# A change to a kernel

A Trainium2 kernel in raw Bass for eight cores. Each change is traced through the code before it is run; then its result is given, and at the end why.

## The inputs

From the reference program:

~~~python
D_MODEL = 1024
BATCH = 4
SEQ = 4096
DEPTH = 1
HEAD_DIM = 64
MIX_WIDTH = D_MODEL
A_WIDTH = MIX_WIDTH // 2
B_WIDTH = MIX_WIDTH - A_WIDTH
A_HEADS = A_WIDTH // HEAD_DIM
B_Q_HEADS = B_WIDTH // HEAD_DIM
B_KV_HEADS = 2
B_KV_WIDTH = B_KV_HEADS * HEAD_DIM
IN_WIDTH = 3 * A_WIDTH + B_WIDTH + 2 * B_KV_WIDTH
A_CONFIGS = ((128, 1), (512, 4), (2048, 16))
A_BLOCK = 64
B_HALF_WINDOW = 128
B_BLOCK = 128
N_GROUPS = 4
EXPERTS_PER_GROUP = 8
N_EXPERTS = N_GROUPS * EXPERTS_PER_GROUP
TOP_K = 2
D_EXPERT = D_MODEL // 2
PLE_DIM = 256
EPS = 1e-6
NEG = -1e30
kernel_name = "hybrid_dilated_swa_hiermoe_encoder"
def setup_inputs(seed: int = 0) -> dict:
    key = jax.random.key(seed)
    ks = jax.random.split(key, 20)
    f32 = jnp.float32
    def nrm(k, shape, scale):
        return jax.random.normal(k, shape, f32) * scale
    def gain(k, shape):
        return 1.0 + 0.05 * jax.random.normal(k, shape, f32)
    return {
        "x": nrm(ks[0], (BATCH, SEQ, D_MODEL), 1.0),
        "p": nrm(ks[1], (DEPTH, BATCH, SEQ, PLE_DIM), 1.0),
        "g_mix": gain(ks[2], (DEPTH, D_MODEL)),
        "w_in": nrm(ks[3], (DEPTH, D_MODEL, IN_WIDTH), D_MODEL ** -0.5),
        "sink": nrm(ks[4], (DEPTH, B_Q_HEADS), 0.5),
        "g_grp_a": gain(ks[5], (DEPTH, A_WIDTH)),
        "g_grp_b": gain(ks[6], (DEPTH, B_WIDTH)),
        "w_out": nrm(ks[7], (DEPTH, MIX_WIDTH, D_MODEL), MIX_WIDTH ** -0.5),
        "g_ffn": gain(ks[8], (DEPTH, D_MODEL)),
        "w_router_group": nrm(ks[9], (DEPTH, D_MODEL, N_GROUPS), D_MODEL ** -0.5),
        "b_router_group": nrm(ks[10], (DEPTH, N_GROUPS), 0.01),
        "w_router_expert": nrm(ks[11], (DEPTH, D_MODEL, N_EXPERTS), D_MODEL ** -0.5),
        "b_router_expert": nrm(ks[12], (DEPTH, N_EXPERTS), 0.01),
        "w_expert_gate": nrm(ks[13], (DEPTH, N_EXPERTS, D_MODEL, D_EXPERT), D_MODEL ** -0.5),
        "w_expert_up": nrm(ks[14], (DEPTH, N_EXPERTS, D_MODEL, D_EXPERT), D_MODEL ** -0.5),
        "w_expert_down": nrm(ks[15], (DEPTH, N_EXPERTS, D_EXPERT, D_MODEL), D_EXPERT ** -0.5),
        "g_ple": gain(ks[16], (DEPTH, D_MODEL)),
        "w_ple_gate": nrm(ks[17], (DEPTH, D_MODEL, D_MODEL), D_MODEL ** -0.5),
        "w_ple_proj": nrm(ks[18], (DEPTH, PLE_DIM, D_MODEL), PLE_DIM ** -0.5),
        "g_final": gain(ks[19], (D_MODEL,)),
    }
~~~

## The kernel

This version passes the check below. Parts that the changes do not touch are left out, as marked.

~~~python
import os
from contextlib import ExitStack
import numpy as np
import concourse.bass as bass
import concourse.mybir as mybir
from concourse.bass_utils import run_bass_kernel_spmd
F32 = mybir.dt.float32
BF16 = mybir.dt.bfloat16
I32 = mybir.dt.int32
U8 = mybir.dt.uint8
AF = mybir.ActivationFunctionType
ALU = mybir.AluOpType
AX = mybir.AxisListType
NTOK = 2048
NLOC = 3072
EPS = 1e-6
ARENA = 209920
NEXP = 32
CAP = 192
HC = CAP // 2
NRD = -(-NTOK // CAP) - 1
class Buf:
    __slots__ = ("name", "w", "r")
    def __init__(self, name):
        self.name = name
        self.w = None
        self.r = {}
class Sched:
    ENG = ("pe", "act", "dve", "pool", "sp")
    def __init__(self, nc, stack, tag=""):
# ... lines 31 to 42 left out
        for e in ("pe", "act", "dve", "pool"):
            self.sems[e] = stack.enter_context(nc.semaphore("s_" + tag + e))
# ... lines 45 to 67 left out
    def _deps(reads, writes):
        toks = []
        for b in reads:
            toks.append(b.w)
        for b in writes:
            toks.append(b.w)
            for k, v in b.r.items():
                toks.append((k, v))
        return toks
    def op(self, eng, fn, reads=(), writes=()):
        if self.hold is not None:
            self.hold.append(lambda: self.op(eng, fn, reads, writes))
            return
        waits = self._need(eng, self._deps(reads, writes))
        self.cnt[eng] += 1
        tok = (eng, self.cnt[eng])
        self.prog.append((eng, waits, fn, tok, 1))
        for b in reads:
            if b.r.get(eng, 0) < tok[1]:
                b.r[eng] = tok[1]
        for b in writes:
            b.w = tok
            b.r = {}
        return tok
    def dma(self, q, fn, reads=(), writes=(), sem=None):
        if self.hold is not None:
            self.hold.append(lambda: self.dma(q, fn, reads, writes, sem))
            return
        if sem is None:
            sem = "d_" + (writes[0].name if writes else reads[0].name)
        if sem not in self.sems:
            self.sems[sem] = self.stack.enter_context(self.nc.semaphore(self.tag + sem))
            self.cnt[sem] = 0
        waits = self._need(q, self._deps(reads, writes))
        self.cnt[sem] += 16
        tok = (sem, self.cnt[sem])
        self.prog.append((q, waits, fn, tok, 16))
        for b in reads:
            if b.r.get(sem, 0) < tok[1]:
                b.r[sem] = tok[1]
        for b in writes:
            b.w = tok
            b.r = {}
        return tok
    def here(self, eng, fn, reads=()):
        waits = self._need(eng, self._deps(reads, ()))
        self.prog.append((eng, waits, fn, None, 0))
    def barrier(self, skip=()):
        toks = [(k, v) for k, v in self.cnt.items() if v > 0 and k not in skip]
        for e in self.ENG:
            waits = self._need(e, toks)
            if waits:
                self.prog.append((e, waits, None, None, 0))
    def fence_marks(self):
        for k, v in self.cnt.items():
            if k in self.must and v > 0:
                self.must[k].add(v)
    def fence(self):
        for e in self.ENG:
            for k, v in self.cnt.items():
                if v > 0:
                    self.eng(e).wait_ge(self.sems[k], self.level(k, v))
    def eng(self, e):
        nc = self.nc
        return {"pe": nc.tensor, "act": nc.scalar, "dve": nc.vector, "pool": nc.gpsimd, "sp": nc.sync}[e]
    def level(self, k, v):
        if k not in self.must:
            return v
        while v not in self.rank[k]:
            v += 1
        return self.rank[k][v]
    def emit(self):
        for k, vals in self.must.items():
            for v in sorted(vals):
                if v not in self.rank[k] and v > self.last[k]:
                    self.done[k] += 1
                    self.rank[k][v] = self.done[k]
            self.last[k] = self.cnt[k]
        for eng, waits, fn, tok, inc in self.prog:
            eo = self.eng(eng)
            for k, v in waits:
                eo.wait_ge(self.sems[k], self.level(k, v))
            if fn is None:
                continue
            ins = fn(eo)
            if tok is None:
                continue
            k, v = tok
            if k in self.must:
                if v in self.rank[k]:
                    ins.then_inc(self.sems[k], 1)
            else:
                ins.then_inc(self.sems[k], inc)
        self.prog = []
class Arena:
    def __init__(self, nc, nbytes):
        self.t = nc.alloc_sbuf_tensor("arena", [128, nbytes], U8)
        self.n = nbytes
        self.top = 0
    def alloc(self, free, dtype):
        es = 4 if dtype in (F32, I32) else 2
        n = es
        for s in free:
            n *= s
        off = (self.top + 63) // 64 * 64
        assert off + n <= self.n, ("arena overflow", off + n, self.n)
        self.top = off + n
        v = self.t[:, off:off + n].bitcast(dtype)
        if len(free) == 2:
            v = v.rearrange("p (a b) -> p a b", a=free[0])
        elif len(free) == 3:
            v = v.rearrange("p (a b c) -> p a b c", a=free[0], b=free[1])
        return v
def build_nc():
    nc = bass.Bass("TRN2", target_bir_lowering=False)
    def din(name, shape):
        return nc.dram_tensor(name, list(shape), F32, kind="ExternalInput").ap()
# ... lines 185 to 202 left out
    y = nc.dram_tensor("y", [NTOK, 1024], F32, kind="ExternalOutput").ap()
    h2d = nc.dram_tensor("h2d", [NTOK, 1024], BF16).ap()
    y2 = nc.dram_tensor("y2", [2 * NTOK, 1024], F32).ap()
    wsd = nc.dram_tensor("wsd", [4, 128, 4, 2], F32).ap()
    ohd = nc.dram_tensor("ohd", [8, 128, 128], F32).ap()
    wbf = nc.dram_tensor("wbf", [NEXP, 128, 12288], BF16).ap()
    with ExitStack() as stack:
        S = Sched(nc, stack)
        A = Arena(nc, ARENA)
        ps = nc.alloc_psum_tensor("ps", [128, 8, 512], F32)
        b_ps = [Buf("ps%d" % i) for i in range(8)]
        def psb(i):
            return ps[:, i, :]
        def psb16(i):
            return ps[:, i, :].bitcast(BF16)
        early_off = A.top
# ... lines 219 to 223 left out
        before = A.alloc((128,), BF16)
        every = A.alloc((128,), BF16)
        junk4 = A.alloc((1024,), BF16)
        early_end = A.top
        ident_f = A.alloc((128,), F32)
        ident_b = A.alloc((128,), BF16)
        gT = A.alloc((32,), F32)
        esink = A.alloc((8,), F32)
        st4 = A.alloc((6, 16), F32)
        b_junk4 = Buf("junk4")
        b_stm = [Buf("stm%d" % t) for t in range(16)]
        b_st4 = [Buf("st4_%d" % t) for t in range(16)]
# ... lines 236 to 256 left out
        b_ident, b_gall, b_gT, b_wr, b_rbias, b_esink, b_gfin = [Buf(n) for n in
            ("ident", "gall", "gT", "wr", "rbias", "esink", "gfin")]
# ... lines 259 to 309 left out
        TAB_OFF = ARENA - 12288
        XHI_OFF = ARENA - 24576
        keep = A.top
        A.top = TAB_OFF
        TA = A.alloc((12, 256), BF16)
        TB = A.alloc((8, 384), BF16)
        A.top = keep
        b_tab = Buf("tab")
        CFG = ((128, 1), (512, 4), (2048, 16))
        def rstd_ops(ssq, tmp, out, n, bufs):
            S.op("dve", lambda e: e.tensor_scalar(out=tmp, in0=ssq, scalar1=1.0 / n, scalar2=EPS,
                                                  op0=ALU.mult, op1=ALU.add), reads=bufs, writes=bufs)
            S.op("act", lambda e: e.activation(out=tmp, in_=tmp, func=AF.Sqrt), reads=bufs, writes=bufs)
            S.op("dve", lambda e: e.reciprocal(out=out, in_=tmp), reads=bufs, writes=bufs)
        R1 = A.alloc((65536 // 2,), BF16)
        QT_A = R1[:, 0:8192].rearrange("p (a b) -> p a b", a=4)
        KT_A = R1[:, 8192:8192 + 12288].rearrange("p (a b) -> p a b", a=4)
        VT_A = R1[:, 20480:20480 + 12288].rearrange("p (a b) -> p a b", a=4)
# ... lines 328 to 330 left out
        QT_B = A.alloc((4, 2048), BF16)
        KT_B = A.alloc((2, 2176), BF16)
        VT_B = A.alloc((2176,), BF16)
# ... lines 334 to 370 left out
        def load_wblk(bi):
            S.dma("pool", lambda e, bi=bi: e.dma_start(
                out=wblk[bi % 2], in_=w_in[:, 768 * bi:768 * (bi + 1)].rearrange("(k p) c -> p k c", p=128)),
                writes=[b_wblk[bi % 2]])
        b_cast = {ei: Buf("cast%d" % ei) for ei in range(1, NEXP) if ei == 1 or ei % 4 != 1}
        def cast_expert(ei, after=()):
            for j in range(3):
                S.dma("pool", lambda e, j=j: e.dma_start(
                    out=wbf[ei, :, 4096 * j:4096 * (j + 1)], in_=wexp[ei, :, 4096 * j:4096 * (j + 1)],
                    max_dma_last_dim=8192), reads=list(after) if j == 0 else [], sem="d_cast%d" % ei)
            b_cast[ei].w = ("d_cast%d" % ei, S.cnt["d_cast%d" % ei])
# ... lines 382 to 406 left out
        def evac(out_ap, in_ap, reads, writes):
            evac_rr[0] += 1
            if evac_rr[0] % 2 == 0:
                S.op("act", lambda e: e.copy(out=out_ap, in_=in_ap), reads=reads, writes=writes)
            else:
                S.op("dve", lambda e: e.tensor_copy(out=out_ap, in_=in_ap), reads=reads, writes=writes)
        pbank = [2]
        def proj_fm(wb, lhs_fn, dst, dbuf, tok_blocks):
            for (t0, n) in tok_blocks:
                pb = pbank[0]
                pbank[0] = 2 + (pbank[0] - 2 + 1) % 6
                for k in range(8):
                    S.op("pe", lambda e, k=k, pb=pb, t0=t0, n=n: e.matmul(
                        psb(pb)[:, 0:n], lhsT=lhs_fn(k), rhs=hT[:, k, t0:t0 + n], start=(k == 0), stop=(k == 7)),
                        reads=[wb, b_hT[t0 // 512]], writes=[b_ps[pb]])
                evac(dst[:, t0:t0 + n], psb(pb)[:, 0:n], [b_ps[pb]], [dbuf])
# ... lines 423 to 446 left out
        S.barrier(skip=casts)
        S.emit()
        A.top = r3_off
# ... lines 450 to 453 left out
        NPT = 10
        PT = [A.alloc((2, 512), BF16) for _ in range(NPT)]
# ... lines 456 to 464 left out
        OT_BANKS = (4, 5)
        EP_BANKS = (6, 7)
        rot = {"st": 0, "pt": 0, "ot": 0, "ep": 0}
        def next_ep():
            rot["ep"] += 1
            return EP_BANKS[rot["ep"] % 2]
# ... lines 471 to 547 left out
        def v_batch(src_buf, grp, vi):
            bk = next_ep()
            for s_, (tidx, nk, src) in enumerate(grp):
                S.op("pe", lambda e, s_=s_, nk=nk, src=src: e.transpose(
                    out=psb16(bk)[0:nk, 128 * s_:128 * (s_ + 1)], in_=src, identity=ident_b),
                    reads=[src_buf, b_ident], writes=[b_ps[bk]])
            t0, n = grp[0][0], len(grp)
            nk = grp[0][1]
            S.op("dve", lambda e: e.tensor_copy(
                out=Vc[vi][0:nk, t0:t0 + n, :, 0:64],
                in_=psb16(bk)[0:nk, 0:128 * n].rearrange("p (t h c) -> p t h c", t=n, h=2)),
                reads=[b_ps[bk]], writes=[b_Vc[vi]])
        def dil(ap2, d):
            return ap2.rearrange("p (u d) -> p d u", d=d)
        groups = []
        for jj in range(4):
            for c, (_, d) in enumerate(CFG):
                N = NTOK // d // 128
# ... lines 566 to 578 left out
                def reg(c0, w, r, j, q0, bo, nk=128, qd=qd, kd=kd):
                    return (c0, w, lambda e_: kd[64 * e_:64 * e_ + 64, r, 128 * j:128 * j + nk],
                            lambda e_: qd[64 * e_:64 * e_ + 64, r, q0:q0 + w], bo)
                def vt(r, j, vid=vid, vi=vi):
                    return lambda e_, nk: Vc[vi][0:nk, vid(r, j), e_, :]
                def unit(regs, nk=128, tabs=tabs):
                    return {"regs": regs, "nk": nk, "tab": tabs, "Kb": b_KA, "Qb": b_QA, "pv": []}
                def pvs(mm, dst, src, c=c, vi=vi):
                    return {"mm": mm, "dst": dst, "src": src, "add": c > 0, "Vb": b_Vc[vi]}
# ... lines 588 to 633 left out
            def breg(c0, w, j, q0, bo, hp=hp, g=g):
                return (c0, w, lambda e_: KT_B[64 * e_:64 * e_ + 64, g, 128 * j:128 * j + 128],
                        lambda e_: QT_B[64 * e_:64 * e_ + 64, hp, q0:q0 + w], bo)
            def vt(j, vi=vi, g=g):
                return lambda e_, nk: Vc[vi][0:nk, j, g, :]
# ... lines 639 to 671 left out
        A.top = r1_off + 40960
        wout_b = A.alloc((8, 1024), BF16)
        gffn = A.alloc((1024,), F32)
        A.top = keep
# ... lines 676 to 709 left out
        S.barrier(skip=casts)
        S.emit()
        def pipeline(n, stages):
            ns = len(stages)
            for i in range(n + ns - 1):
                for s_, f_ in enumerate(stages):
                    t_ = i - s_
                    if 0 <= t_ < n:
                        f_(t_)
        A.top = XHI_OFF
        x1hi = A.alloc((6, 1024), F32)
        X1 = [x1lo[:, t, :] for t in range(10)] + [x1hi[:, t, :] for t in range(6)]
        A.top = after_o
# ... lines 723 to 732 left out
        A.top = r1_off + 61440
        Ot = [A.alloc((4, CAP), F32)]
        assert A.top <= r1_off + 65536
        A.top = r2_off + 24576
        Ot.append(A.alloc((4, CAP), F32))
        OHT = A.alloc((2, 128), F32)
# ... lines 739 to 745 left out
        b_x1 = [[Buf("x1_%d_%d" % (t, hf)) for hf in range(2)] for t in range(16)]
# ... lines 747 to 749 left out
        NSLOT = 4
        W_OFF = [r2_off, r1_off + 40960, r2_off + 24576, r2_off + 2 * 24576]
# ... lines 752 to 763 left out
        def load_expert(ei, js=(0, 1, 2)):
            s_ = ei % NSLOT
            al = olap.pop(s_, [])
            for j in js:
                if ei in b_cast:
                    S.dma("sp", lambda e, j=j: e.dma_start(
                        out=wslot[s_][:, 4096 * j:4096 * (j + 1)], in_=wbf[ei, :, 4096 * j:4096 * (j + 1)]),
                        reads=[b_cast[ei]], writes=[b_w[s_][j]] + (al if j == 0 else []), sem="h_w%d_%d" % (s_, j))
                    continue
                S.dma("pool", lambda e, j=j: e.dma_start(
                    out=wslot[s_][:, 4096 * j:4096 * (j + 1)], in_=wexp[ei, :, 4096 * j:4096 * (j + 1)],
                    max_dma_last_dim=8192), writes=[b_w[s_][j]] + (al if j == 0 else []))
# ... lines 776 to 810 left out
        def a3_s2(t):
            s = t % 3
            for hf in range(2):
                ob = 2 + (2 * t + hf) % 3
                S.op("dve", lambda e, hf=hf, ob=ob: e.tensor_tensor(
                    out=X1[t][:, 512 * hf:512 * (hf + 1)], in0=xs3[s][:, 512 * hf:512 * (hf + 1)],
                    in1=psb(ob), op=ALU.add),
                    reads=[b_xs3[s], b_ps[ob]], writes=[b_x1[t][hf]])
            S.op("act", lambda e: e.activation(out=junk4, in_=X1[t], func=AF.Square,
                                               accum_out=stm[:, 0, t:t + 1]),
                 reads=b_x1[t], writes=[b_junk4, b_stm[t]])
        def m1_r(t):
            S.op("dve", lambda e: e.tensor_scalar(out=stm[:, 1, t:t + 1], in0=stm[:, 0, t:t + 1], scalar1=1.0 / 1024,
                                                  scalar2=EPS, op0=ALU.mult, op1=ALU.add),
                 reads=[b_stm[t]], writes=[b_stm[t]])
            S.op("act", lambda e: e.activation(out=stm[:, 1, t:t + 1], in_=stm[:, 1, t:t + 1], func=AF.Sqrt),
                 reads=[b_stm[t]], writes=[b_stm[t]])
# ... lines 828 to 861 left out
        def pump(n):
            for _ in range(min(n, len(drip))):
                drip.pop(0)()
        o_ = [0]
        def carve(n):
            v = rt[:, o_[0]:o_[0] + n]
            o_[0] += n
            return v
        def r3(v):
            return v.rearrange("p (t e) -> p t e", t=4)
# ... lines 872 to 885 left out
        def bc3(v, n):
            return v.unsqueeze(2).to_broadcast([128, 4, n])
# ... lines 888 to 905 left out
        def list_end(T, bps, bi):
            T.op("dve", lambda e: e.tensor_copy(out=lid[0:HC], in_=lists[:, :, 0, :]), reads=[bps], writes=[bi])
            T.op("dve", lambda e: e.tensor_scalar(out=lnull[0:HC], in0=lid[0:HC], scalar1=0.5, scalar2=1048576.0,
                                                  op0=ALU.is_lt, op1=ALU.mult), reads=[bi], writes=[bi])
            T.op("dve", lambda e: e.scalar_tensor_tensor(out=lid[0:HC], in0=lid[0:HC], scalar=-1.0, in1=lnull[0:HC],
                                                         op0=ALU.add, op1=ALU.add), reads=[bi], writes=[bi])
            T.op("dve", lambda e: e.tensor_copy(out=dsti[0:HC], in_=lid[0:HC]), reads=[bi], writes=[bi])
            T.op("dve", lambda e: e.tensor_single_scalar(out=toki[0:HC], in_=dsti[0:HC], scalar=1,
                                                         op=ALU.arith_shift_right), reads=[bi], writes=[bi])
            T.op("dve", lambda e: e.tensor_copy(out=wall[0:HC], in_=lists[:, :, 1, :]), reads=[bps, bi], writes=[bi])
        def route(g):
            def D(fn, extra_r=(), extra_w=()):
                S.op("dve", fn, reads=[b_rt] + list(extra_r), writes=[b_rt] + list(extra_w))
            def first_max(vals, vmax, pr, n, oh):
                D(lambda e: e.reduce_max(out=vmax, in_=vals, axis=AX.X))
                D(lambda e: e.tensor_tensor(out=oh, in0=vals, in1=bc3(vmax, n), op=ALU.is_equal))
                D(lambda e: e.tensor_tensor(out=oh, in0=oh, in1=pr.unsqueeze(1).to_broadcast([128, 4, n]),
                                            op=ALU.mult), [b_rc])
                D(lambda e: e.reduce_max(out=mx, in_=oh, axis=AX.X))
                D(lambda e: e.tensor_tensor(out=oh, in0=oh, in1=bc3(mx, n), op=ALU.is_equal))
# ... lines 926 to 944 left out
            S.op("dve", lambda e: e.tensor_tensor(out=mb.rearrange("p t e -> p (t e)"), in0=OHT[:, 0, :],
                                                  in1=OHT[:, 1, :], op=ALU.add), reads=[b_OHT], writes=[b_mb])
            for c in range(2):
                S.dma("sp", lambda e, c=c: e.dma_start(out=ohd[2 * g + c], in_=OHT[:, c, :]), reads=[b_OHT],
# ... lines 949 to 953 left out
            for i, (lh, rh, t0) in enumerate(pp):
                out_ = pos[:, 32 * t0:128] if i == 0 else pos[:, 32 * t0:128].rearrange("p (t e) -> p t e", e=32)
                S.op("pe", lambda e, lh=lh, rh=rh, out_=out_, i=i: e.matmul(
                    out_, lhsT=lh, rhs=rh, start=(i == 0), stop=(i == len(pp) - 1)),
                    reads=[b_mb, b_mrun, b_rc], writes=[b_ps[5]])
            D(lambda e: e.tensor_reduce(out=msum, in_=mb.rearrange("p t e -> p e t"), axis=AX.X, op=ALU.add), [b_mb])
            D(lambda e: e.tensor_tensor(out=mrun, in0=mrun, in1=msum, op=ALU.add), [b_mrun], [b_mrun])
            D(lambda e: e.reduce_sum(out=gsum, in_=gsh, axis=AX.X))
            D(lambda e: e.tensor_scalar(out=den_, in0=ex, scalar1=1.0, scalar2=None, op0=ALU.add))
            D(lambda e: e.tensor_tensor(out=den_, in0=den_, in1=gsum, op=ALU.mult))
            D(lambda e: e.reciprocal(out=w01[:, :, 0], in_=den_))
            D(lambda e: e.tensor_tensor(out=w01[:, :, 1], in0=w01[:, :, 0], in1=ex, op=ALU.mult))
            pos4 = pos.rearrange("p (t e) -> p t e", t=4)
            tm3 = tmp.rearrange("p t g e -> p t (g e)")
            for c in range(2):
                D(lambda e, c=c: e.tensor_tensor(out=tm3, in0=pos4, in1=OHT[:, c, :].rearrange("p (t e) -> p t e", t=4),
                                                 op=ALU.mult), [b_ps[5], b_OHT])
                D(lambda e, c=c: e.reduce_sum(out=posx[:, 4 * g:4 * g + 4, c], in_=tm3, axis=AX.X), (), [b_pos])
            S.dma("sp", lambda e: e.dma_start(out=wsd[g], in_=w01), reads=[b_rt], writes=[b_ohd], sem="d_ohd")
            for c in range(2):
                list_part(S, g, c, OHT[:, c, :], (b_O, b_OHT, b_R, b_ps[1], b_pos), w01[:, :, c])
            if g == 3:
                list_end(S, b_ps[1], b_idx)
                load_expert(1)
                tot = psb(5)[:, 320:352]
                S.op("pe", lambda e: e.matmul(tot, lhsT=every, rhs=mrun, start=True, stop=True),
                     reads=[b_mrun, b_rc], writes=[b_ps[5]])
                D(lambda e: e.reduce_max(out=nmax, in_=tot, axis=AX.X), [b_ps[5]])
                D(lambda e: e.tensor_tensor(out=rct, in0=nmax.to_broadcast([128, NRD]), in1=thr, op=ALU.is_gt), [b_rc])
                D(lambda e: e.reduce_sum(out=nrf, in_=rct, axis=AX.X))
                D(lambda e: e.tensor_scalar(out=nround, in0=nrf, scalar1=1.0, scalar2=None, op0=ALU.add), (),
                  [b_nround])
        def pipeline_back(n, stages):
            ns = len(stages)
            for i in range(n + ns - 1):
                for s_ in range(ns - 1, -1, -1):
                    if 0 <= i - s_ < n:
                        stages[s_](i - s_)
                    if s_ < 3:
                        pump(8)
            pump(len(drip))
        pipeline_back(16, [a3_s0, a3_s1, a3_s2, m1_r, m1_s0, m1_s1])
        A.top = moe_off
        NX, NY = 3, 4
# ... lines 998 to 1000 left out
        hid = [A.alloc((4, CAP), BF16)]
        assert A.top <= XHI_OFF, A.top
        A.top = early_off
        sg = [A.alloc((2, CAP), F32) for _ in range(2)]
        hid.append(A.alloc((4, CAP), BF16))
        assert A.top <= early_end
        b_xtok = [[Buf("xtok%d_%d" % (i, j)) for j in range(2)] for i in range(NX)]
        b_hT = [Buf("hT0"), Buf("hT1")]
# ... lines 1009 to 1011 left out
        b_y2 = [Buf("y2_%d" % i) for i in range(NY)]
        moe_al = b_mixT + b_mixn + b_h2 + b_h2f + [b_rt, b_mb, b_mbx, b_R, b_junk4]
        class Stage:
            def __init__(self, T, bufs):
                self.T = T
                self.n = 0
                self.ps, self.w, self.xt, self.ht, self.hd, self.sgb, self.yo, self.yd = bufs
            def load_x(self, i, tok, xin, al=()):
                s = i % NX
                for j in range(2):
                    self.T.dma("pool", lambda e, j=j: e.indirect_dma_start(
                        out=xtok[s][0:HC, j, :], out_offset=None, in_=h2d,
                        in_offset=bass.IndirectOffsetOnAxis(ap=tok(j), axis=0),
                        bounds_check=bnd_tok, oob_is_err=False),
                        reads=xin, writes=[self.xt[s][j]] + (list(al) if j == 0 else []))
            def turn_x(self, i):
                s = i % 2
                for k in range(8):
                    for j in range(2):
                        c0 = (k % 4) * CAP + HC * j
                        self.T.op("pe", lambda e, k=k, j=j, c0=c0: e.transpose(
                            out=psb16(k // 4)[:, c0:c0 + HC], in_=xtok[i % NX][0:HC, j, 128 * k:128 * (k + 1)],
                            identity=ident_b[0:HC, 0:HC]), reads=[self.xt[i % NX][j]], writes=[self.ps[k // 4]])
                for hh in range(2):
                    src = psb16(hh)[:, 0:4 * CAP].rearrange("p (k t) -> p k t", k=4)
                    dst = hT_e[s][:, 4 * hh:4 * hh + 4, :]
                    if hh:
                        self.T.op("act", lambda e, src=src, dst=dst: e.copy(out=dst, in_=src),
                                  reads=[self.ps[hh]], writes=[self.ht[s]])
                    else:
                        self.T.op("dve", lambda e, src=src, dst=dst: e.tensor_copy(out=dst, in_=src),
                                  reads=[self.ps[hh]], writes=[self.ht[s]])
            def up(self, i, sl):
                s = i % 2
                for fp in range(2):
                    gb, ub = 2 + 2 * fp, 3 + 2 * fp
                    for (bk, wt, j) in ((gb, wg_b, 0), (ub, wu_b, 1)):
                        for f in (2 * fp, 2 * fp + 1):
                            c0 = CAP * (f % 2)
                            for k in range(8):
                                self.T.op("pe", lambda e, k=k, f=f, bk=bk, wt=wt, c0=c0: e.matmul(
                                    psb(bk)[:, c0:c0 + CAP], lhsT=wt[sl][:, k, 128 * f:128 * (f + 1)],
                                    rhs=hT_e[s][:, k, :], start=(k == 0), stop=(k == 7)),
                                    reads=[self.w[sl][j], self.ht[s]], writes=[self.ps[bk]])
                    self.T.op("act", lambda e, gb=gb, fp=fp: e.activation(
                        out=sg[fp].rearrange("p a b -> p (a b)"), in_=psb(gb)[:, 0:2 * CAP], func=AF.Silu),
                        reads=[self.ps[gb]], writes=[self.sgb[fp]])
                    self.T.op("dve", lambda e, ub=ub, fp=fp: e.tensor_tensor(
                        out=hid[s][:, 2 * fp:2 * fp + 2, :], in0=sg[fp],
                        in1=psb(ub)[:, 0:2 * CAP].rearrange("p (a b) -> p a b", a=2), op=ALU.mult),
                        reads=[self.sgb[fp], self.ps[ub]], writes=[self.hd[s]])
            def down(self, i, sl, wt, dst, xin):
                s = i % 2
                for j in range(2):
                    yi = (2 * i + j) % NY
                    for hf in range(2):
                        bk = 6 + hf
                        for f in range(4):
                            self.T.op("pe", lambda e, f=f, j=j, hf=hf, bk=bk: e.matmul(
                                psb(bk)[0:HC, :], lhsT=hid[s][:, f, HC * j:HC * (j + 1)],
                                rhs=wd_b[sl][:, f, 512 * hf:512 * (hf + 1)], start=(f == 0), stop=(f == 3)),
                                reads=[self.hd[s], self.w[sl][2]], writes=[self.ps[bk]])
                        if hf:
                            self.T.op("act", lambda e, j=j, hf=hf, bk=bk, yi=yi: e.activation(
                                out=yo[yi][0:HC, 512 * hf:512 * (hf + 1)], in_=psb(bk)[0:HC, :], func=AF.Copy,
                                scale=wt(j)), reads=[self.ps[bk]] + xin, writes=[self.yo[yi]])
                        else:
                            self.T.op("dve", lambda e, j=j, hf=hf, bk=bk, yi=yi: e.tensor_scalar(
                                out=yo[yi][0:HC, 512 * hf:512 * (hf + 1)], in0=psb(bk)[0:HC, :],
                                scalar1=wt(j), scalar2=None, op0=ALU.mult),
                                reads=[self.ps[bk]] + xin, writes=[self.yo[yi]])
                    self.T.dma("pool", lambda e, j=j, yi=yi: e.indirect_dma_start(
                        out=y2, out_offset=bass.IndirectOffsetOnAxis(ap=dst(j), axis=0),
                        in_=yo[yi][0:HC, :], in_offset=None, bounds_check=bnd_dst, oob_is_err=False),
                        reads=[self.yo[yi]] + xin, writes=[self.yd[yi]])
        def col(v, ei):
            return lambda j: v[0:HC, j, ei:ei + 1]
        M = Stage(S, (b_ps, b_w, b_xtok, b_hT, b_hid, b_sg, b_yo, b_y2))
        for i in range(NX):
            S.op("dve" if i < 2 else "pool", lambda e, i=i: e.memset(xtok[i], 0.0),
                 writes=b_xtok[i] + (moe_al if i in (0, 2) else []))
        for i in range(NX - 1):
            M.load_x(i, col(toki, i), [b_idx] + b_h2d)
        load_expert(2)
        load_expert(3)
        M.turn_x(0)
        A.top = W_OFF[0]
        wpg_b = A.alloc((8, 1024), BF16)
        gfin = A.alloc((1024,), F32)
        gple = A.alloc((1024,), F32)
        assert A.top <= W_OFF[0] + 24576
        A.top = W_OFF[1]
        wpp_b = A.alloc((2, 1024), BF16)
        pbf = A.alloc((16, 256), BF16)
        pT = [A.alloc((2, 128), BF16) for _ in range(2)]
        xn4 = [A.alloc((1024,), BF16) for _ in range(2)]
        hT3 = [A.alloc((8, 128), BF16) for _ in range(2)]
        assert A.top <= W_OFF[1] + 24576
        A.top = W_OFF[2]
        yt = [A.alloc((1024,), F32) for _ in range(3)]
        sgm = [A.alloc((512,), F32) for _ in range(2)]
        assert A.top <= XHI_OFF
        b_wpg, b_wpp, b_gple, b_pbf = Buf("wpg"), Buf("wpp"), Buf("gple"), Buf("pbf")
        b_pT = [Buf("pT0"), Buf("pT1")]
        b_yg = [Buf("yg%d" % t) for t in range(16)]
        b_xn4 = [Buf("xn4_0"), Buf("xn4_1")]
        b_hT3 = [Buf("hT3_0"), Buf("hT3_1")]
        b_sgm = [Buf("sgm0"), Buf("sgm1")]
        b_yt = [Buf("yt%d" % i) for i in range(3)]
        b_st4f = [Buf("st4f%d" % t) for t in range(16)]
        part = []
        for ei in range(NEXP):
            M.up(ei, ei % NSLOT)
            if ei + 1 < NEXP:
                M.turn_x(ei + 1)
            if ei + NX - 1 < NEXP:
                M.load_x(ei + NX - 1, col(toki, ei + NX - 1), [b_idx])
            M.down(ei, ei % NSLOT, col(wall, ei), col(dsti, ei), [b_idx])
            nx = ei + NSLOT
            if nx < NEXP and nx in b_cast:
                load_expert(nx)
            elif nx < NEXP:
                part = [(nx, (j,)) for j in range(3)]
            if part:
                load_expert(*part.pop(0))
            if ei == NEXP - 3:
                S.dma("pool", lambda e: e.dma_start(out=wpg_b, in_=w_pg.rearrange("(k p) c -> p k c", p=128)),
                      writes=[b_wpg] + b_w[0])
                S.dma("sp", lambda e: e.dma_start(out=gfin, in_=g_final.partition_broadcast(128)),
                      writes=[b_gfin] + b_w[0])
                S.dma("sp", lambda e: e.dma_start(out=gple, in_=g_ple.partition_broadcast(128)), writes=[b_gple])
            if ei == NEXP - 2:
                S.dma("pool", lambda e: e.dma_start(out=pbf, in_=pl.rearrange("(t p) c -> p t c", p=128)),
                      writes=[b_pbf] + b_w[1])
                S.dma("pool", lambda e: e.dma_start(out=wpp_b, in_=w_pp.rearrange("(k p) c -> p k c", p=128)),
                      writes=[b_wpp])
        for en in S.ENG:
            S.here(en, None, reads=[b_nround, b_ohd])
        S.fence_marks()
        S.emit()
        rounds = nc.values_load(nround[0:1, 0:1], min_val=1, max_val=NRD + 1,
                                skip_runtime_bounds_check_because="counts of 2048 pairs give at most NRD + 1 rounds")
        A.top = W_OFF[2]
        Ot[:] = [A.alloc((4, CAP), F32) for _ in range(2)]
        OH2 = A.alloc((2, 128), F32)
        Rt = A.alloc((4, 2, 64), F32)
        w2 = A.alloc((4, 2), F32)
        cix = A.alloc((2,), I32)
        cid = A.alloc((2,), I32)
        cw = A.alloc((2,), F32)
        assert A.top <= W_OFF[3]
        with nc.If(rounds > 1):
            S.fence()
            L_T = Sched(nc, stack, "l_")
            def clear(T):
                T.barrier()
                T.emit()
                nums = sorted(h.num for h in T.sems.values())
                assert nums[-1] - nums[0] == len(nums) - 1
                nc.all_engine_barrier(sems_to_clear=range(nums[0], nums[-1] + 1))
            nc.all_engine_barrier()
            with nc.Fori(1, rounds) as _:
                q_O = [Buf("qO0"), Buf("qO1")]
                q_H, q_R, q_P, q_p, q_i, q_w = [Buf("q%d" % i) for i in range(6)]
                L_T.op("dve", lambda e: e.tensor_scalar(out=posx, in0=posx, scalar1=-float(CAP), scalar2=None,
                                                        op0=ALU.add), writes=[q_p])
                for g in range(4):
                    L_T.dma("sp", lambda e, g=g: e.dma_start(out=OH2, in_=ohd[2 * g:2 * g + 2].rearrange("c p e -> p c e")),
# ... lines 1180 to 1186 left out
                O_T = Sched(nc, stack, "o_")
                with nc.Fori(0, NEXP) as ex_:
# ... lines 1189 to 1193 left out
                    O = Stage(O_T, [ob_ps, ob_w * 4, ob_x] + ob)
                    for j in range(3):
                        O_T.dma("pool", lambda e, j=j: e.dma_start(
                            out=wslot[3][:, 4096 * j:4096 * (j + 1)],
                            in_=wexp[bass.ds(ex_, 1), :, 4096 * j:4096 * (j + 1)].rearrange("o p f -> (o p) f"),
                            max_dma_last_dim=8192), writes=[ob_w[0][j]])
                    for dst, src in ((cix, toki), (cid, dsti), (cw, wall)):
                        O_T.dma("sp", lambda e, dst=dst, src=src: e.dma_start(
                            out=dst[0:HC, :].unsqueeze(2), in_=src[0:HC, :, bass.ds(ex_, 1)], allow_slow_non_contiguous=True), writes=[ob_c])
                    one = lambda v: lambda j: v[0:HC, j:j + 1]
                    O.load_x(0, one(cix), [ob_c])
                    O.turn_x(0)
                    O.up(0, 3)
                    O.down(0, 3, one(cw), one(cid), [ob_c])
                    clear(O_T)
            nc.all_engine_barrier()
        nc.end_ifs()
        def p_g(t, c):
            S.dma("pool", lambda e: e.indirect_dma_start(
                out=X1[t], out_offset=None, in_=y2, in_offset=bass.IndirectOffsetOnAxis(ap=yrow[:, t, c:c + 1], axis=0),
                bounds_check=bnd_dst, oob_is_err=False, compute_op=ALU.add),
                reads=b_y2, writes=[b_yg[t]] + b_x1[t])
        for i in range(16 + 3):
            if i < 16:
                p_g(i, 0)
            if i >= 3:
                p_g(i - 3, 1)
        def p_c(t):
            S.op("act", lambda e: e.activation(out=junk4, in_=X1[t], func=AF.Square,
                                               accum_out=st4[:, 0, t:t + 1]),
                 reads=b_x1[t], writes=[b_junk4, b_st4[t]])
            if t % 4 == 3:
                sl_ = slice(t - 3, t + 1)
                rstd_ops(st4[:, 0, sl_], st4[:, 1, sl_], st4[:, 2, sl_], 1024, b_st4[sl_])
        def p_n(t):
            s = t % 2
            S.op("dve", lambda e: e.scalar_tensor_tensor(
                out=xn4[s], in0=X1[t], scalar=st4[:, 2, t:t + 1], in1=gple, op0=ALU.mult, op1=ALU.mult),
                reads=b_x1[t] + [b_st4[t], b_gple], writes=[b_xn4[s]])
        def p_t(t):
            s = t % 2
            for k in range(8):
                S.op("pe", lambda e, k=k: e.transpose(
                    out=psb16(0)[:, 128 * k:128 * (k + 1)], in_=xn4[s][:, 128 * k:128 * (k + 1)],
                    identity=ident_b), reads=[b_xn4[s], b_ident], writes=[b_ps[0]])
            for c in range(2):
                S.op("pe", lambda e, c=c: e.transpose(
                    out=psb16(1)[:, 128 * c:128 * (c + 1)], in_=pbf[:, t, 128 * c:128 * (c + 1)],
                    identity=ident_b), reads=[b_pbf, b_ident], writes=[b_ps[1]])
        def p_e(t):
            s = t % 2
            S.op("act", lambda e: e.copy(out=hT3[s], in_=psb16(0).rearrange("p (k t) -> p k t", k=8)),
                 reads=[b_ps[0]], writes=[b_hT3[s]])
            S.op("act", lambda e: e.copy(
                out=pT[s], in_=psb16(1)[:, 0:256].rearrange("p (c t) -> p c t", c=2)),
                reads=[b_ps[1]], writes=[b_pT[s]])
        def p_m(t):
            s = t % 2
            for hf in range(2):
                gbk = 2 + 2 * s + hf
                for k in range(8):
                    S.op("pe", lambda e, k=k, hf=hf, gbk=gbk: e.matmul(
                        psb(gbk), lhsT=hT3[s][:, k, :], rhs=wpg_b[:, k, 512 * hf:512 * (hf + 1)],
                        start=(k == 0), stop=(k == 7)),
                        reads=[b_hT3[s], b_wpg], writes=[b_ps[gbk]])
        def p_q(t):
            s = t % 2
            for hf in range(2):
                pbk = 6 + hf
                for c in range(2):
                    S.op("pe", lambda e, c=c, hf=hf, pbk=pbk: e.matmul(
                        psb(pbk), lhsT=pT[s][:, c, :], rhs=wpp_b[:, c, 512 * hf:512 * (hf + 1)],
                        start=(c == 0), stop=(c == 1)),
                        reads=[b_pT[s], b_wpp], writes=[b_ps[pbk]])
        def p_a(t):
            s = t % 2
            for hf in range(2):
                gbk = 2 + 2 * s + hf
                S.op("act", lambda e, hf=hf, gbk=gbk: e.activation(out=sgm[hf], in_=psb(gbk), func=AF.Sigmoid),
                     reads=[b_ps[gbk]], writes=[b_sgm[hf]])
        def p_d(t):
            for hf in range(2):
                S.op("dve", lambda e, hf=hf: e.tensor_tensor(out=sgm[hf], in0=sgm[hf], in1=psb(6 + hf), op=ALU.mult),
                     reads=[b_sgm[hf], b_ps[6 + hf]], writes=[b_sgm[hf]])
            for hf in range(2):
                S.op("dve", lambda e, hf=hf: e.tensor_tensor(
                    out=X1[t][:, 512 * hf:512 * (hf + 1)], in0=X1[t][:, 512 * hf:512 * (hf + 1)],
                    in1=sgm[hf], op=ALU.add), reads=[b_sgm[hf], b_x1[t][hf]], writes=[b_x1[t][hf]])
        def p_f(t):
            S.op("act", lambda e: e.activation(out=junk4, in_=X1[t], func=AF.Square,
                                               accum_out=st4[:, 3, t:t + 1]),
                 reads=b_x1[t], writes=[b_junk4, b_st4f[t]])
        def p_r(t):
            if t % 4 == 3:
                sl_ = slice(t - 3, t + 1)
                rstd_ops(st4[:, 3, sl_], st4[:, 4, sl_], st4[:, 5, sl_], 1024, b_st4f[sl_])
        def p_y(t):
            s = t % 3
            S.op("dve", lambda e: e.scalar_tensor_tensor(
                out=yt[s], in0=X1[t], scalar=st4[:, 5, t:t + 1], in1=gfin, op0=ALU.mult, op1=ALU.mult),
                reads=b_x1[t] + [b_st4f[t], b_gfin], writes=[b_yt[s]])
            S.dma("sp", lambda e: e.dma_start(out=y[128 * t:128 * (t + 1), :], in_=yt[s]),
                  reads=[b_yt[s]], sem="d_y%d" % s)
        order = ((p_e, 6), (p_a, 7), (p_m, 6), (p_t, 5), (p_d, 7), (p_q, 6), (p_n, 4), (p_c, 0), (p_f, 8), (p_y, 12), (p_r, 8))
        for i in range(16 + 12):
            for f_, lag_ in order:
                if 0 <= i - lag_ < 16:
                    f_(i - lag_)
        S.barrier()
        S.emit()
    return nc
_NC_CACHE = {}
def _get_nc():
    if "nc" not in _NC_CACHE:
        _NC_CACHE["nc"] = build_nc()
    return _NC_CACHE["nc"]
def kernel(x, p, g_mix, w_in, sink, g_grp_a, g_grp_b, w_out, g_ffn,
           w_router_group, b_router_group, w_router_expert, b_router_expert,
           w_expert_gate, w_expert_up, w_expert_down, g_ple, w_ple_gate, w_ple_proj,
           g_final):
    f = lambda a: np.ascontiguousarray(np.asarray(a, dtype=np.float32))
    x = f(x)
    p = f(p)
    wexp = np.empty((NEXP, 128, 12288), np.float32)
    wexp[:, :, 0:4096] = f(w_expert_gate[0]).reshape(NEXP, 8, 128, 512).transpose(0, 2, 1, 3).reshape(NEXP, 128, 4096)
    wexp[:, :, 4096:8192] = f(w_expert_up[0]).reshape(NEXP, 8, 128, 512).transpose(0, 2, 1, 3).reshape(NEXP, 128, 4096)
    wexp[:, :, 8192:] = f(w_expert_down[0]).reshape(NEXP, 4, 128, 1024).transpose(0, 2, 1, 3).reshape(NEXP, 128, 4096)
    shared = {
# ... lines 1322 to 1331 left out
        b, hf = c // 2, c % 2
# ... lines 1333 to 1346 left out
        b, hf = c // 2, c % 2
# ... lines 1348 to 1354 left out
~~~

## The check

Each version is built for the chip and then run in the instruction-level simulator with its race detector on. The run must end, and the outputs must be finite and agree with the reference within bounds. A version can fail by a data race, a semaphore race, a deadlock, NaN or inf, wrong values, a read of memory that it has not written, or a refusal by the build. The simulator fills memory that was never written with NaN and refuses most reads of bytes that still belong to an earlier tile. The race detector takes semaphore waits and drains, with what follows from them, as order. Queue order serves between TensorE's matmuls and transposes, except in the row-tile case below; on another engine it does not order a compute instruction's write after an earlier compute instruction's read, whatever the distance. It also counts as data races, when nothing orders them, two engines on one PSUM bank and 32-partition quadrant, reads included; two matmuls from different row tiles of one tiling mode into one bank and quadrant; and two Pool instructions in which different Q7 cores both read or both write the same 16 partitions, the cores being counted from each operand's start partition. A wait on an engine's compute instruction covers its earlier compute instructions. Most reads of SBUF or PSUM bytes last written under another tensor's name are refused, padding included.

## Change 1, to the kernel above

~~~diff
--- before.py
+++ after.py
@@ -1103,20 +1103,26 @@
         A.top = W_OFF[1]
         wpp_b = A.alloc((2, 1024), BF16)
         pbf = A.alloc((16, 256), BF16)
-        pT = [A.alloc((2, 128), BF16) for _ in range(2)]
+        pT = A.alloc((32, 128), BF16)
+        yt = [A.alloc((1024,), F32)]
+        assert A.top <= W_OFF[1] + 24576
+        A.top = W_OFF[2]
+        yt += [A.alloc((1024,), F32) for _ in range(2)]
+        FL = 4
+        ss, ry, ru = [A.alloc((16 + FL, 2), F32) for _ in range(3)]
+        b_ss = [Buf("ss%d" % i) for i in range(16 + FL)]
+        junk5 = A.alloc((1024,), BF16)
         xn4 = [A.alloc((1024,), BF16) for _ in range(2)]
         hT3 = [A.alloc((8, 128), BF16) for _ in range(2)]
-        assert A.top <= W_OFF[1] + 24576
-        A.top = W_OFF[2]
-        yt = [A.alloc((1024,), F32) for _ in range(3)]
         sgm = [A.alloc((512,), F32) for _ in range(2)]
         assert A.top <= XHI_OFF
         b_wpg, b_wpp, b_gple, b_pbf = Buf("wpg"), Buf("wpp"), Buf("gple"), Buf("pbf")
-        b_pT = [Buf("pT0"), Buf("pT1")]
+        b_pT = Buf("pT")
         b_yg = [Buf("yg%d" % t) for t in range(16)]
         b_xn4 = [Buf("xn4_0"), Buf("xn4_1")]
         b_hT3 = [Buf("hT3_0"), Buf("hT3_1")]
         b_sgm = [Buf("sgm0"), Buf("sgm1")]
+        b_junk5 = Buf("junk5")
         b_yt = [Buf("yt%d" % i) for i in range(3)]
         b_st4f = [Buf("st4f%d" % t) for t in range(16)]
         part = []
@@ -1213,40 +1219,52 @@
                 out=X1[t], out_offset=None, in_=y2, in_offset=bass.IndirectOffsetOnAxis(ap=yrow[:, t, c:c + 1], axis=0),
                 bounds_check=bnd_dst, oob_is_err=False, compute_op=ALU.add),
                 reads=b_y2, writes=[b_yg[t]] + b_x1[t])
-        for i in range(16 + 3):
-            if i < 16:
-                p_g(i, 0)
-            if i >= 3:
-                p_g(i - 3, 1)
+        for t in range(19):
+            if t < 16:
+                p_g(t, 0)
+            if t >= 3:
+                p_g(t - 3, 1)
+        for q in range(4):
+            for i in range(8):
+                S.op("pe", lambda e, i=i, q=q: e.transpose(
+                    out=psb16(q % 2)[:, 128 * i:128 * (i + 1)], in_=pbf[:, 4 * q + i // 2, 128 * (i % 2):128 * (i % 2 + 1)],
+                    identity=ident_b), reads=[b_pbf, b_ident], writes=[b_ps[q % 2]])
+            S.op("act", lambda e, q=q: e.copy(out=pT[:, 8 * q:8 * q + 8, :],
+                                         in_=psb16(q % 2).rearrange("p (c t) -> p c t", c=8)),
+                 reads=[b_ps[q % 2]], writes=[b_pT])
+        S.op("pool", lambda e: e.memset(ss, 1.0), writes=b_ss)
         def p_c(t):
-            S.op("act", lambda e: e.activation(out=junk4, in_=X1[t], func=AF.Square,
-                                               accum_out=st4[:, 0, t:t + 1]),
-                 reads=b_x1[t], writes=[b_junk4, b_st4[t]])
-            if t % 4 == 3:
-                sl_ = slice(t - 3, t + 1)
-                rstd_ops(st4[:, 0, sl_], st4[:, 1, sl_], st4[:, 2, sl_], 1024, b_st4[sl_])
+            S.op("act", lambda e: e.activation(out=junk5, in_=X1[t], func=AF.Square, scale=1.0 / 32,
+                                               accum_out=ss[:, t, 0:1]),
+                 reads=b_x1[t], writes=[b_junk5, b_ss[t]])
+        def p_s(i):
+            b = [b_ss[i]]
+            x, y0, u = ss[:, i, :], ry[:, i, :], ru[:, i, :]
+            S.op("dve", lambda e: e.tensor_scalar(out=x, in0=x, scalar1=EPS, scalar2=None, op0=ALU.add), reads=b, writes=b)
+            S.op("dve", lambda e: e.tensor_single_scalar(out=u.bitcast(I32), in_=x.bitcast(I32), scalar=1,
+                                                         op=ALU.arith_shift_right), reads=b, writes=b)
+            S.op("dve", lambda e: e.tensor_scalar(out=y0.bitcast(I32), in0=u.bitcast(I32), scalar1=-1.0,
+                                                  scalar2=1597463007.0, op0=ALU.mult, op1=ALU.add), reads=b, writes=b)
+            for _ in range(3):
+                S.op("pool", lambda e: e.tensor_tensor(out=u, in0=y0, in1=y0, op=ALU.mult), reads=b, writes=b)
+                S.op("pool", lambda e: e.tensor_tensor(out=u, in0=u, in1=x, op=ALU.mult), reads=b, writes=b)
+                S.op("pool", lambda e: e.tensor_scalar(out=u, in0=u, scalar1=-0.5, scalar2=1.5, op0=ALU.mult,
+                                                       op1=ALU.add), reads=b, writes=b)
+                S.op("pool", lambda e: e.tensor_tensor(out=y0, in0=y0, in1=u, op=ALU.mult), reads=b, writes=b)
         def p_n(t):
             s = t % 2
-            S.op("dve", lambda e: e.scalar_tensor_tensor(
-                out=xn4[s], in0=X1[t], scalar=st4[:, 2, t:t + 1], in1=gple, op0=ALU.mult, op1=ALU.mult),
-                reads=b_x1[t] + [b_st4[t], b_gple], writes=[b_xn4[s]])
+            S.op("dve", lambda e: e.tensor_tensor(out=xn4[s], in0=X1[t], in1=gple, op=ALU.mult),
+                 reads=b_x1[t] + [b_gple], writes=[b_xn4[s]])
         def p_t(t):
             s = t % 2
             for k in range(8):
                 S.op("pe", lambda e, k=k: e.transpose(
-                    out=psb16(0)[:, 128 * k:128 * (k + 1)], in_=xn4[s][:, 128 * k:128 * (k + 1)],
-                    identity=ident_b), reads=[b_xn4[s], b_ident], writes=[b_ps[0]])
-            for c in range(2):
-                S.op("pe", lambda e, c=c: e.transpose(
-                    out=psb16(1)[:, 128 * c:128 * (c + 1)], in_=pbf[:, t, 128 * c:128 * (c + 1)],
-                    identity=ident_b), reads=[b_pbf, b_ident], writes=[b_ps[1]])
+                    out=psb16(s)[:, 128 * k:128 * (k + 1)], in_=xn4[s][:, 128 * k:128 * (k + 1)],
+                    identity=ident_b), reads=[b_xn4[s], b_ident], writes=[b_ps[s]])
         def p_e(t):
             s = t % 2
-            S.op("act", lambda e: e.copy(out=hT3[s], in_=psb16(0).rearrange("p (k t) -> p k t", k=8)),
-                 reads=[b_ps[0]], writes=[b_hT3[s]])
-            S.op("act", lambda e: e.copy(
-                out=pT[s], in_=psb16(1)[:, 0:256].rearrange("p (c t) -> p c t", c=2)),
-                reads=[b_ps[1]], writes=[b_pT[s]])
+            S.op("act", lambda e: e.copy(out=hT3[s], in_=psb16(s).rearrange("p (k t) -> p k t", k=8)),
+                 reads=[b_ps[s]], writes=[b_hT3[s]])
         def p_m(t):
             s = t % 2
             for hf in range(2):
@@ -1262,15 +1280,16 @@
                 pbk = 6 + hf
                 for c in range(2):
                     S.op("pe", lambda e, c=c, hf=hf, pbk=pbk: e.matmul(
-                        psb(pbk), lhsT=pT[s][:, c, :], rhs=wpp_b[:, c, 512 * hf:512 * (hf + 1)],
+                        psb(pbk), lhsT=pT[:, 2 * t + c, :], rhs=wpp_b[:, c, 512 * hf:512 * (hf + 1)],
                         start=(c == 0), stop=(c == 1)),
-                        reads=[b_pT[s], b_wpp], writes=[b_ps[pbk]])
+                        reads=[b_pT, b_wpp], writes=[b_ps[pbk]])
         def p_a(t):
             s = t % 2
             for hf in range(2):
                 gbk = 2 + 2 * s + hf
-                S.op("act", lambda e, hf=hf, gbk=gbk: e.activation(out=sgm[hf], in_=psb(gbk), func=AF.Sigmoid),
-                     reads=[b_ps[gbk]], writes=[b_sgm[hf]])
+                S.op("act", lambda e, hf=hf, gbk=gbk: e.activation(out=sgm[hf], in_=psb(gbk), func=AF.Sigmoid,
+                                                                   scale=ry[:, t, 0:1]),
+                     reads=[b_ps[gbk], b_ss[t]], writes=[b_sgm[hf]])
         def p_d(t):
             for hf in range(2):
                 S.op("dve", lambda e, hf=hf: e.tensor_tensor(out=sgm[hf], in0=sgm[hf], in1=psb(6 + hf), op=ALU.mult),
@@ -1280,24 +1299,21 @@
                     out=X1[t][:, 512 * hf:512 * (hf + 1)], in0=X1[t][:, 512 * hf:512 * (hf + 1)],
                     in1=sgm[hf], op=ALU.add), reads=[b_sgm[hf], b_x1[t][hf]], writes=[b_x1[t][hf]])
         def p_f(t):
-            S.op("act", lambda e: e.activation(out=junk4, in_=X1[t], func=AF.Square,
-                                               accum_out=st4[:, 3, t:t + 1]),
-                 reads=b_x1[t], writes=[b_junk4, b_st4f[t]])
-        def p_r(t):
-            if t % 4 == 3:
-                sl_ = slice(t - 3, t + 1)
-                rstd_ops(st4[:, 3, sl_], st4[:, 4, sl_], st4[:, 5, sl_], 1024, b_st4f[sl_])
+            S.op("act", lambda e: e.activation(out=junk5, in_=X1[t], func=AF.Square, scale=1.0 / 32,
+                                               accum_out=ss[:, t + FL, 1:2]),
+                 reads=b_x1[t], writes=[b_junk5, b_ss[t + FL]])
         def p_y(t):
             s = t % 3
             S.op("dve", lambda e: e.scalar_tensor_tensor(
-                out=yt[s], in0=X1[t], scalar=st4[:, 5, t:t + 1], in1=gfin, op0=ALU.mult, op1=ALU.mult),
-                reads=b_x1[t] + [b_st4f[t], b_gfin], writes=[b_yt[s]])
+                out=yt[s], in0=X1[t], scalar=ry[:, t + FL, 1:2], in1=gfin, op0=ALU.mult, op1=ALU.mult),
+                reads=b_x1[t] + [b_ss[t + FL], b_gfin], writes=[b_yt[s]])
             S.dma("sp", lambda e: e.dma_start(out=y[128 * t:128 * (t + 1), :], in_=yt[s]),
                   reads=[b_yt[s]], sem="d_y%d" % s)
-        order = ((p_e, 6), (p_a, 7), (p_m, 6), (p_t, 5), (p_d, 7), (p_q, 6), (p_n, 4), (p_c, 0), (p_f, 8), (p_y, 12), (p_r, 8))
-        for i in range(16 + 12):
-            for f_, lag_ in order:
-                if 0 <= i - lag_ < 16:
+        order = ((p_e, 2, 16), (p_a, 3, 16), (p_m, 2, 16), (p_t, 1, 16), (p_d, 3, 16), (p_q, 2, 16), (p_n, 0, 16), (p_c, 0, 16),
+                 (p_f, 4, 16), (p_s, 0, 16 + FL), (p_y, 5, 16))
+        for i in range(16 + 5):
+            for f_, lag_, n_ in order:
+                if 0 <= i - lag_ < n_:
                     f_(i - lag_)
         S.barrier()
         S.emit()
~~~

### Trace

1. The hunks in order.
 - Allocation: `pT` becomes one (32,128) BF16 tile. `yt[0]` moves to slot 1. Slot 2 now holds `yt[1:3]`, `ss`/`ry`/`ru` (20,2), `junk5`, `xn4`, `hT3` and `sgm`.
 - Names: `b_pT` is now one Buf, and `b_ss[20]` and `b_junk5` are new.
 - The gather loop only has its variable renamed.
 - 32 transposes of `pbf` go up front through banks 0/1, with four ACT copies. A Pool memset of `ss` follows.
 - `p_c` and `p_f` write `ss`. `p_s` computes rsqrt by bit trick plus Newton steps on DVE and Pool. `p_n` drops the rstd factor, and `p_a` takes it as its scale.
 - `p_t` and `p_e` alternate banks 0/1, and `p_q` reads `pT[:, 2*t+c, :]`.
 - `order` carries new lags and counts over 21 trips.

2. Space in slot 1. wpp_b is 2·1024·2 = 4096, pbf 16·256·2 = 8192, pT 32·128·2 = 8192 and yt[0] 4096. The sum is 24576, and `assert A.top <= W_OFF[1] + 24576` admits equality. All pieces are multiples of 64, so no padding enters. In slot 2, 8192 for yt, three times 160 bytes padded to 192 (576), junk5 2048, xn4 4096, hT3 4096 and sgm 4096 give 23104. That is below the 24576 slot size, so slot 3 is untouched.

3. May `pT` and `yt[0]` overwrite weights of expert 29 that are still being read? The pbf DMA at ei = 30 has `writes=[b_pbf] + b_w[1]`, so it waits for PE's reads of slot 1. The transposes read `b_pbf`, and the ACT copy waits for them on `b_ps[q % 2]`. The `pT` write is therefore behind expert 29. `yt[0]` is written much later, after the gathers.

4. The Pool memset of `ss` names only fresh Bufs, while its bytes are expert 30's weights. What orders it? Just before it on the Pool queue stand the `p_g` calls with `reads=b_y2`. Pool waits there for the last scatters, which themselves waited for `b_yo`, written by ACT and DVE from PE's `down(31)`. A wait on that PE matmul covers the earlier ones of expert 30, and those had waited for the load of slot 2. The memset is ordered.

5. The other new tenants of slot 2: `junk5` (ACT) and `xn4` (DVE) read `b_x1[t]`, whose last writer is a `p_g` DMA, so both come after the same scatters. `hT3` and `sgm` follow PE work that depends on xn4. `yt` follows X1. If the overflow branch runs, its Ot, OH2 and the rest share these bytes, but it ends in `nc.all_engine_barrier()`.

6. Early transposes for q = 0, 1, 3. q = 0 fills psb16(0) columns 0..1023, 2048 bytes, exactly one bank. i = 0..7 take pbf tiles 0..3, halves 0 and 1. The copy fills pT 0..7. q = 1 uses bank 1. q = 2 writes bank 0 only after the q = 0 copy, through `b_ps[0]`. q = 3 fills pT 24..31 from tiles 12..15. Entry 2t+c is tile t, half c, which is what `p_q` reads. The output dtype equals the input dtype, as a transpose needs. The copy reads bf16 from PSUM, a legal read.

7. Loop by hand.
 - i = 0: p_n(0), p_c(0), p_s(0).
 - i = 1: p_t(0) into bank 0, p_n(1), p_c(1), p_s(1).
 - i = 2: p_e(0), p_m(0) into banks 2,3, p_t(1) into bank 1, p_q(0) into banks 6,7.
 - i = 3: p_e(1), p_a(0) on banks 2,3, p_m(1) into banks 4,5, p_t(2) into bank 0 after p_e(0), p_d(0) reading 6,7, and only then p_q(1) into 6,7.
 - i = 4: p_f(0) writes ss[4] column 1 before p_s(4).
 - i = 5: p_y(0) reads ry[4] column 1.
 
 The last trips: i = 18 holds p_a(15) and p_d(15), i = 19 has p_f(15) and p_s(19), and i = 20 has p_y(15). Each value exists before its use in program order, so stale data or a wait on something issued later does not occur.

8. Is anything in `ss` read unwritten? p_s(0..3) read column 1 before any p_f, and p_s(16..19) read column 0 with no p_c. `e.memset(ss, 1.0)` covers all 20×2 entries, and each p_c and p_f waits for it on `b_ss`. The unused lanes compute rsqrt(1), which is finite.
 Does the accumulator output add to that 1.0? The Trainium skill's "ScalarE activation tables" page says that the fp32 results are summed in the engine's accumulator. No seed from the destination is described.

9. Rsqrt. Square with scale 1/32 sums x²/1024, the mean, and EPS is then added. The shift is on an int32 view, which is raw bits. The next op is integer data through fp32: u ≈ 532676608 for x = 1, and 1597463007 − u ≈ 1.065e9 fits int32. The fp32 internal format loses low bits, at most some 64 to 128 units, about 1e-5 relative. Could that spoil the result? The guess is already 3% off, and three Newton steps take 3% to near 1e-3, 3e-6 and fp32 rounding. The signs are right: y·(1.5 − 0.5·x·y²). Values stay positive for any mean square of moderate size.

10. Pool operands: all are SBUF, start at partition 0 and use the same partitions per core, so no Q7 core meets another core's partitions. In-place elementwise ops use identical patterns. Every step names `b_ss[i]`, so each one asks for an order after the last. `_need` is left out, but route's chains on one Buf and one engine pass through it as well; what it emits for Pool is not printed.

11. Algebra of the gate: (x·g·r)W = r·((x·g)W), because r is per token and tokens are the output partitions. `scale=ry[:, t, 0:1]` is a [128,1] fp32 operand, applied before Sigmoid. `reads` includes `b_ss[t]`, so ACT waits for Pool's last write. bf16 rounding of x·g is relative, so precision is unchanged.

12. Removed parts: the `rstd_ops` calls and `b_st4`/`b_st4f` guarded only st4, which nothing here reads any more. `junk4` is likewise unused in this tail. Lambdas bind through function locals or defaults, q and i included. No new DMA semaphore appears.

13. Weighing. No fault emerged. The riskiest access is the Pool memset of `ss` over expert 30's weights with no alias Buf; it is closed by `reads=b_y2` in the `p_g` calls before it on Pool. Next comes the same-engine Pool chain, resting on the unseen `_need`. The forecast is a pass.

Verdict before the run: it passes the check (chance of passing: 83 in 100).

### Result

The version passed the check. It also gave the right result on a Trainium2 chip.

## Why change 1 passed

A near version failed with a data race:

~~~text
PsumBankConflict: PSUM bank conflict (core 0): Activation READ(ps) and the earlier PE WRITE(ps) both use PSUM bank 1, partitions 0-31, and nothing orders them: the earlier instruction is PE instruction #7179 and engine Activation is only synchronized with PE instructions through #7171.
Prior Instruction I-13740 :  PE Matmult out=[dt.bfloat16@ps_set+1920:[[8192, 128], [1, 128]]] in=[dt.bfloat16@arena_set+2720:[[104960, 128], [1, 128]], dt.bfloat16@arena_set+30976:[[104960, 128], [1, 128]]] start_tensor_calc=True stop_tensor_calc=True is_transpose=True tile_size=(128, 128) tile_position=(0, 0)  update:S[s_pe]++1
[cut]
~~~

From that version to this one:

~~~diff
--- before.py
+++ after.py
@@ -1227,8 +1227,8 @@
         for q in range(4):
             for i in range(8):
-                S.op("pe", lambda e, i=i: e.transpose(
+                S.op("pe", lambda e, i=i, q=q: e.transpose(
                     out=psb16(q % 2)[:, 128 * i:128 * (i + 1)], in_=pbf[:, 4 * q + i // 2, 128 * (i % 2):128 * (i % 2 + 1)],
                     identity=ident_b), reads=[b_pbf, b_ident], writes=[b_ps[q % 2]])
-            S.op("act", lambda e: e.copy(out=pT[:, 8 * q:8 * q + 8, :],
+            S.op("act", lambda e, q=q: e.copy(out=pT[:, 8 * q:8 * q + 8, :],
                                          in_=psb16(q % 2).rearrange("p (c t) -> p c t", c=8)),
                  reads=[b_ps[q % 2]], writes=[b_pT])
~~~

`S.op` only stores its function in `prog`; `ins = fn(eo)` runs later in `emit`, while waits come from Bufs computed at the call. A loop variable that changes before `emit` must therefore be bound as a default or function local. Here the transposes carry `i=i, q=q` and the copy `q=q`, so operands match `writes=[b_ps[q % 2]]` and `reads=[b_ps[q % 2]]`: groups 0 and 2 in bank 0, 1 and 3 in bank 1.

The near version left `q` free, so every group was emitted with q = 3, on bank 1, while the bookkeeping still alternated banks. The message fits. Offset 1920 is 1024 + 7·128, the i = 7 slice of bank 1. PE #7179 lies 8 instructions, one group, after #7171, the last one Activation had waited for. The pair is likely the q = 0 copy against the q = 1 group: that group took `b_ps[1]`, so neither side waited for the other. By the same binding, all four copies would have written only `pT[:, 24:32, :]`, leaving entries 0 to 23 without data (not run).

The late call is the code's rule; the bank conflict is the message's, and the Trainium skill's PSUM page calls it a hardware error on one bank and quadrant. Elsewhere the tail is ordered by, among others, the `b_ss` chain, `reads=b_y2` before the `ss` memset, and `b_ps`.

The trace in hindsight. The forecast was right. The deciding words are in step 12: "Lambdas bind through function locals or defaults, q and i included." They are correct but quote neither lambda and do not mention that `emit` calls them later; step 6's bank rotation depends on them. The totals 24576 and 23104, the integers 532676608 and 1597463007 and the loop trips all hold. Step 13 ranked the `ss` memset as riskiest, while the near version broke at the binding. Step 10 rested on the left-out `_need`; the clean run settles that the Pool chain on `b_ss` is ordered for the race detector, and the chip result agrees for the inputs run. The accumulator question of step 8 and the rsqrt accuracy of step 9 are likewise settled for those inputs.

To carry over. When a change adds a Python loop around deferred `S.op` lambdas, check that each loop variable used in an operand is bound as a default or function local, so that the emitted bank is the one named by the Buf in `reads` and `writes`.
